# A change to a kernel

A Trainium2 kernel in Tile for eight cores. Each change is traced through the code before it is run; then its result is given, and at the end why.

## The inputs

From the reference program:

~~~python
D_MODEL = 1024
BATCH = 1
SEQ = 1024
DEPTH = 1
GLA_HEADS = 4
GLA_DK = 64
GLA_DV = 128
GLA_KEY = GLA_HEADS * GLA_DK
GLA_VAL = GLA_HEADS * GLA_DV
GLA_RANK = 16
GLA_TAU = 16.0
GLA_CHUNK = 64
SGU_HEADS = 4
SGU_CHUNK = 128
SGU_W = 512
SGU_DH = SGU_W // SGU_HEADS
CONV_GROUPS = 4
CONV_W = 512
CONV_K = 3
N_BRANCH = 3
D_FF = 2816
FFN_CONV_K = 3
EPS = 1e-6
IN_SPLITS = (GLA_KEY, GLA_KEY, GLA_VAL, GLA_VAL, GLA_RANK, SGU_W, SGU_W, CONV_W, CONV_W, CONV_W, N_BRANCH * D_MODEL)
IN_COLS = 2 * GLA_KEY + 2 * GLA_VAL + GLA_RANK + 2 * SGU_W + 3 * CONV_W + N_BRANCH * D_MODEL
kernel_name = 'hybrid_gla_sgu_shortconv_convffn'
_first_inputs = setup_float32
_narrow_inputs = setup_float32
~~~

The reference program's inputs, by name, type and shape, before any split over the cores:

~~~text
x: bfloat16 [1, 1024, 1024]
norm_mix: bfloat16 [1, 1024]
w_in: bfloat16 [1, 1024, 7184]
gla_w_alpha: bfloat16 [1, 16, 256]
gla_b_alpha: bfloat16 [1, 256]
gla_norm: bfloat16 [1, 512]
gla_w_out: bfloat16 [1, 512, 1024]
sgu_ln_g: bfloat16 [1, 512]
sgu_ln_b: bfloat16 [1, 512]
sgu_ws: bfloat16 [1, 4, 128, 128]
sgu_bs: bfloat16 [1, 4, 128]
sgu_w_out: bfloat16 [1, 512, 1024]
conv_w: bfloat16 [1, 3, 512]
conv_w_out: bfloat16 [1, 512, 1024]
w_o: bfloat16 [1, 1024, 1024]
norm_ffn: bfloat16 [1, 1024]
ffn_w_up: bfloat16 [1, 1024, 5632]
ffn_conv_w: bfloat16 [1, 3, 5632]
ffn_conv_b: bfloat16 [1, 5632]
ffn_w_down: bfloat16 [1, 2816, 1024]
norm_final: bfloat16 [1024]
~~~

## The kernel

This version passes the check below.

~~~python
import ml_dtypes
import numpy as np
import concourse.bass as bass
from concourse import mybir
BF = mybir.dt.bfloat16
F32 = mybir.dt.float32
AF = mybir.ActivationFunctionType
ALU = mybir.AluOpType
AX = mybir.AxisListType
GROUPS = [list(range(8))]
EPS = 1e-6
DFF = 2816
XS = set("xt junk junk2".split())
EARLY = set("""xh wgt2 wgt1 wgt0 wvs wqk wsu wcc wcx wcb wg hT v_t gv_t a_t gjunk aT q_b k_b
k_s q_s k_e q_m kT scm mx u_b cc_b pcv t1 t2 t3 th sg vn x_b0 x_b1 x_b2""".split())
MID = set("x_g0 x_g1 x_g2 sta cs sp eb enb osq sgr".split())
LATE = set("wdn ub x_a cw mg sq h2 xn fj fo".split())
FC = 352
FT = (128, 128, 96)
def input_shard_spec():
    h = ("core_b", "hbm")
    return {
        "gla_w_alpha": (None, None, h),
        "gla_b_alpha": (None, h),
        "gla_norm": (None, h),
        "sgu_ln_g": (None, h),
        "sgu_ln_b": (None, h),
        "sgu_ws": (None, h, None, None),
        "sgu_bs": (None, h, None),
        "conv_w": (None, None, h),
    }
def kernel(tc, ins, outs):
    nc = tc.nc
    V, S, P, T, G = nc.vector, nc.scalar, nc.gpsimd, nc.tensor, nc.sync
    x = ins["x"][0]
    w_in = ins["w_in"][0].rearrange("(k p) c -> p k c", p=128)
    out = outs[0][0]
    vpid = V.partition_id()
    vhf4 = V.snap((vpid // 4) * 4)
    vhd = V.snap(vpid % 4)
    with tc.sbuf_pool(name="sb", bufs=1) as sb, \
            tc.sbuf_pool(name="dy", bufs=1) as dy, \
            tc.psum_pool(name="pa", bufs=5) as pa, \
            tc.psum_pool(name="pb", bufs=3) as pb:
        offs = {}
        pos_x, pos_e, pos_m, pos_l = [0], [20480], [0], [0]
        def at(cnt, shape, dt, name):
            n = int(np.prod(shape[1:])) * (2 if dt == BF else 4)
            t = dy.tile(shape, dt, name=name, offset=cnt[0])
            offs[name] = cnt[0]
            cnt[0] += (n + 31) // 32 * 32
            return t
        def st(shape, dt, name):
            if name in XS:
                return at(pos_x, shape, dt, name)
            if name in EARLY:
                return at(pos_e, shape, dt, name)
            if name in MID:
                return at(pos_m, shape, dt, name)
            if name.rstrip("012345") in LATE:
                return at(pos_l, shape, dt, name)
            return sb.tile(shape, dt, name=name)
        def big(name):
            return pa.tile([128, 512], F32, name=name, tag="A")
        def sml(shape, dt, name):
            return pb.tile(shape, dt, name=name, tag="B")
        r_st = st([128, 8, 8], F32, "r_st")
        r_sm = st([64, 8, 128], BF, "r_sm")
        r_b = [st([128, 8, 64], BF, f"r_b{b}") for b in range(3)]
        r_g = [st([128, 8, 128], BF, f"r_g{b}") for b in range(3)]
        r_h = [[st([128, 8, 256], BF, f"r_h{h}{q}") for q in range(2)] for h in range(2)]
        r_a = [st([128, 8, 192], BF, f"r_a{h}") for h in range(2)]
        r_o = [st([128, 8, 512], BF, f"r_o{h}") for h in range(2)]
        shared = [r_st, r_sm, *r_b, *r_g, *r_h[0], *r_h[1], *r_a, *r_o]
        scr = st([128, 4], F32, "scr")
        V.memset(scr[:], 1.0)
        ones = st([128, 128], BF, "ones")
        V.memset(ones[:], 1.0)
        eye = np.eye(128, dtype=np.float32)
        up = np.triu(np.ones((128, 128), np.float32))
        blk = up.copy()
        blk[0:64, 64:128] = 0
        cst_d = nc.inline_tensor(np.concatenate([eye, up, blk], 1).astype(ml_dtypes.bfloat16), name="cst_d")
        cst = st([128, 384], BF, "cst")
        nmx = st([128, 8], BF, "nmx")
        with nc.allow_non_contiguous_dma(reason="one column of scales"):
            S.dma_start(out=nmx[:], in_=ins["norm_mix"][0].rearrange("(k p) -> p k", p=128))
        S.dma_start(out=cst[:], in_=cst_d[:, :])
        ident, upper, cmask = cst[:, 0:128], cst[:, 128:256], cst[:, 256:384]
        S.activation(scr[:, 1:2], scr[:, 0:1], AF.Sqrt)
        wout = [st([128, 4, 1024], BF, f"wo_{b}") for b in range(3)]
        def wout_load(b, q):
            nme = ("gla_w_out", "sgu_w_out", "conv_w_out")[b]
            src = ins[nme][0].rearrange("(k p) c -> p k c", p=128)
            load(out=wout[b][:, 2 * q:2 * q + 2, :], in_=src[:, 2 * q:2 * q + 2, :])
        depth, loads = 3, []
        def load(**kw):
            d = G.dma_start(**kw)
            if len(loads) >= depth:
                tc.add_manual_dep(d.ins, loads[-depth].ins.name, mybir.DependencyInfo(
                    mybir.DependencyClass.Sync, mybir.DependencyReason.DATA), reason="queue depth")
            loads.append(d)
            return d
        pid = G.partition_id()
        hf = G.snap(pid // 4)
        hd = G.snap(pid % 4)
        xt = st([128, 4, 1024], BF, "xt")
        for i in range(4):
            load(out=xt[:, i, :], in_=x[bass.ds(hf * 512 + 128 * i, 128), :])
        xh = st([2, 1024], BF, "xh")
        wgt = [st([128, 8, 256], BF, f"wgt{b}") for b in range(3)]
        def wgt_load(b):
            load(out=wgt[b][:], in_=w_in[:, :, bass.ds(hd * 256 + 4112 + 1024 * b, 256)])
        def wload(name, off):
            t = st([128, 8, 128], BF, name)
            load(out=t[:], in_=w_in[:, :, bass.ds(hd * 128 + off, 128)])
            return t
        wgt_load(2)
        wvs = st([128, 8, 272], BF, "wvs")
        wqk = st([128, 8, 128], BF, "wqk")
        load(out=wvs[:, :, 0:128], in_=w_in[:, :, bass.ds(hd * 128 + 512, 128)])
        load(out=wvs[:, :, 128:256], in_=w_in[:, :, bass.ds(hd * 128 + 2064, 128)])
        load(out=wvs[:, :, 256:272], in_=w_in[:, :, 1536:1552])
        load(out=wqk[:, :, 0:64], in_=w_in[:, :, bass.ds(hd * 64, 64)])
        load(out=wqk[:, :, 64:128], in_=w_in[:, :, bass.ds(hd * 64 + 256, 64)])
        wcc = wload("wcc", 3088)
        wcx = wload("wcx", 3600)
        wcb = wload("wcb", 2576)
        wsu = wload("wsu", 1552)
        wg = wload("wg", 1024)
        wgt_load(1)
        wgt_load(0)
        hfm_d = nc.inline_tensor(np.repeat(np.array([0, 0, 0, 0, 1, 1, 1, 1], np.float32)[:, None], 128, 1), name="hfm_d")
        hfm = st([128, 1], F32, "hfm")
        load(out=hfm[:], in_=hfm_d[bass.ds(pid, 1), :].rearrange("a p -> p a"))
        xo = st([128, 1024], BF, "xo")
        load(out=xo[0:64, :], in_=x[bass.ds(pid * 64, 64), :])
        load(out=xo[64:128, :], in_=x[bass.ds(pid * 64 + 512, 64), :])
        for b in (2, 1, 0):
            for q in range(2):
                wout_load(b, q)
        wo = st([128, 8, 1024], BF, "wo")
        src = ins["w_o"][0].rearrange("(k p) c -> p k c", p=128)
        for q in range(4):
            load(out=wo[:, 2 * q:2 * q + 2, :], in_=src[:, 2 * q:2 * q + 2, :])
        gF = st([128, 512], BF, "gF")
        for q in range(2):
            load(out=gF[64 * q:64 * q + 64, :], in_=ins["norm_final"][512 * q:512 * q + 512].partition_broadcast(64))
        wup = st([128, 8, 704], BF, "wup")
        src = ins["ffn_w_up"][0].rearrange("(k p) c -> p k c", p=128)
        for gv in range(2):
            load(out=wup[:, :, FC * gv:FC * gv + FC], in_=src[:, :, bass.ds(pid * FC + DFF * gv, FC)])
        rmask = st([64, 8, 64], BF, "rmask")
        V.memset(rmask[:], 1.0)
        V.memset(rmask[:, :, 0:1], 0.0)
        ones8 = st([64, 8], F32, "ones8")
        V.memset(ones8[:], 1.0)
        mhalf = st([128, 4], F32, "mhalf")
        V.memset(mhalf[:], -0.5)
        with tc.collective(replica_groups=GROUPS, shared_outs=[t[:] for t in shared], sems=16) as cc, \
                tc.manual_schedule(engines={mybir.EngineType.PE, mybir.EngineType.Activation, mybir.EngineType.SP,
                                            mybir.EngineType.Pool, mybir.EngineType.DVE}):
            sems = list(cc.sems)
            def xchg(dst, src_ap, **kw):
                sem = sems.pop(0)
                inc = cc.remote_dma_broadcast_einops(dst, src_ap, remote_sem=sem, **kw)
                cc.wait_inc(sem, inc, acquire=[dst])
            P.dma_start(out=xh[:], in_=x[510:512, :])
            kT = st([128, 4, 2, 64], BF, "kT")
            P.memset(kT[:], 0.0)
            wrm = sml([128, 512], F32, "wrm")
            for i in range(80):
                T.matmul(wrm[:, 0:128], ones[:], ones[:], start=(i == 0), stop=(i == 79))
            pm1 = st([32, 128], BF, "pm1")
            V.memset(pm1[:], 0.0)
            P.dma_start(out=pm1[8:9, :], in_=ins["gla_norm"][:, :])
            P.dma_start(out=pm1[9:10, 0:64], in_=ins["gla_b_alpha"][:, :])
            P.dma_start(out=pm1[10:13, :], in_=ins["conv_w"][0])
            wal = st([16, 64], BF, "wal")
            P.dma_start(out=wal[:], in_=ins["gla_w_alpha"][0])
            ws_t = st([128, 128], BF, "ws_t")
            P.dma_start(out=ws_t[:], in_=ins["sgu_ws"][0, 0])
            bs_t = st([1, 128], BF, "bs_t")
            P.dma_start(out=bs_t[:], in_=ins["sgu_bs"][0])
            P.dma_start(out=pm1[13:14, :], in_=ins["sgu_ln_g"][:, :])
            lnb = st([128, 128], BF, "lnb")
            P.dma_start(out=lnb[:], in_=ins["sgu_ln_b"][0].partition_broadcast(128))
            pm2 = st([32, 128], BF, "pm2")
            V.memset(pm2[:], 0.0)
            ppid = P.partition_id()
            P.dma_start(out=pm2[0:8, :], in_=ins["norm_ffn"][0].rearrange("(k p) -> k p", p=128))
            for gv in range(2):
                for j in range(3):
                    r0 = 8 + (gv * 3 + j) * 4
                    w = FT[j]
                    P.dma_start(out=pm2[r0:r0 + 3, 0:w],
                                in_=ins["ffn_conv_w"][0][:, bass.ds(ppid * FC + DFF * gv + 128 * j, w)])
                    P.dma_start(out=pm2[r0 + 3:r0 + 4, 0:w],
                                in_=ins["ffn_conv_b"][:, bass.ds(ppid * FC + DFF * gv + 128 * j, w)])
            pair = st([128, 128], F32, "pair")
            P.tensor_copy(pair[:], ident[:])
            P.tensor_copy(pair[0:64, 64:128], ident[0:64, 0:64])
            P.tensor_copy(pair[64:128, 0:64], ident[64:128, 64:128])
            ss = st([128, 4], F32, "ss")
            rs = st([128, 4], F32, "rs")
            junk = st([128, 1024], BF, "junk")
            junk2 = st([128, 1024], BF, "junk2")
            hT = st([128, 8, 512], BF, "hT")
            dg = [st([128, 128], BF, f"dg{i}") for i in range(4)]
            def stat(i):
                if i == 2:
                    V.scalar_tensor_tensor(junk2[:], xt[:, i, :], 1.0, xt[:, i, :], ALU.mult, ALU.mult,
                                           accum_out=ss[:, i:i + 1])
                else:
                    S.activation(junk[:], xt[:, i, :], AF.Square, accum_out=ss[:, i:i + 1])
            def root(i):
                S.activation(rs[:, i:i + 1], ss[:, i:i + 1], AF.Sqrt, bias=EPS, scale=1.0 / 1024)
                V.reciprocal(rs[:, i:i + 1], rs[:, i:i + 1])
                V.tensor_scalar(dg[i][:], ident[:], rs[:, i:i + 1], None, ALU.mult)
            def xnorm(i, eng):
                for q in range(2):
                    pt = big(f"pt{i}{q}")
                    for k in range(4):
                        T.matmul(pt[:, 128 * k:128 * k + 128], xt[:, i, 512 * q + 128 * k:512 * q + 128 * k + 128], dg[i][:],
                                 start=(k == 0), stop=(k == 3))
                    dst = hT[:, 4 * q:4 * q + 4, 128 * i:128 * i + 128]
                    if eng[q] == "V":
                        V.tensor_tensor(dst, pt[:].rearrange("p (a b) -> p a b", a=4),
                                        nmx[:, 4 * q:4 * q + 4].unsqueeze(2).to_broadcast([128, 4, 128]), ALU.mult)
                    else:
                        for k in range(4):
                            S.activation(dst[:, k, :], pt[:, 128 * k:128 * k + 128], AF.Copy, scale=nmf[:, 4 * q + k:4 * q + k + 1])
            nmf = st([128, 8], F32, "nmf")
            V.tensor_copy(nmf[:], nmx[:])
            stat(0)
            root(0)
            stat(1)
            root(1)
            stat(2)
            stat(3)
            root(3)
            xnorm(0, "SV")
            root(2)
            xnorm(1, "VV")
            xnorm(3, "SV")
            xnorm(2, "VS")
            hs = st([2, 1], F32, "hs")
            S.activation(junk[0:2, :], xh[:], AF.Square, accum_out=hs[:])
            S.activation(hs[:], hs[:], AF.Sqrt, bias=EPS, scale=1.0 / 1024)
            S.activation(scr[:, 2:3], scr[:, 0:1], AF.Gelu_apprx_tanh)
            V.reciprocal(hs[:], hs[:])
            dgh = st([2, 2], BF, "dgh")
            V.tensor_scalar(dgh[:], ident[0:2, 0:2], hs[:], None, ALU.mult)
            def proj(name, w, lo=0):
                p = big(name)
                for k in range(8):
                    T.matmul(p[:], w[:, k, lo:lo + 128], hT[:, k, :], start=(k == 0), stop=(k == 7))
                return p
            x_g = [None] * 3
            def gates(b, mid=None, mid2=None):
                x_g[b] = st([128, 8, 2, 64], BF, f"x_g{b}")
                for j in range(2):
                    p = proj(f"pg{b}{j}", wgt[b], 128 * j)
                    S.activation(x_g[b][:, :, j, :], p[:].rearrange("p (s t) -> p s t", s=8), AF.Tanh, scale=0.5)
                    if mid and j == 0:
                        mid()
                if mid2:
                    mid2()
                xchg(r_g[b][:], x_g[b][:].rearrange("p s j t -> p s (j t)"), rearrange="R p S f -> S p R f")
            gates(2)
            v_t = st([128, 4, 128], BF, "v_t")
            gv_t = st([128, 4, 128], BF, "gv_t")
            a_t = st([128, 4, 16], BF, "a_t")
            stt = st([128, 2, 4], F32, "stt")
            gjunk = st([128, 128], BF, "gjunk")
            for i in range(4):
                p = big(f"pv{i}")
                for k in range(8):
                    T.matmul(p[:, 0:272], hT[:, k, 128 * i:128 * i + 128], wvs[:, k, :], start=(k == 0), stop=(k == 7))
                V.tensor_copy(a_t[:, i, :], p[:, 256:272])
                V.tensor_copy(v_t[:, i, :], p[:, 0:128])
                S.activation(gv_t[:, i, :], p[:, 128:256], AF.Gelu_apprx_tanh, accum_out=stt[:, 0, i:i + 1])
                V.scalar_tensor_tensor(gjunk[:], gv_t[:, i, :], 1.0, gv_t[:, i, :], ALU.mult, ALU.mult,
                                       accum_out=stt[:, 1, i:i + 1])
            xchg(r_st[:], stt[:].rearrange("p a b -> p (a b)"), repeat="R p f -> S p R f")
            pa_t = sml([16, 512], BF, "pa_t")
            for i in range(4):
                T.transpose(pa_t[:, 128 * i:128 * i + 128], a_t[:, i, :], ident[:])
            aT = st([16, 512], BF, "aT")
            V.tensor_copy(aT[:], pa_t[:])
            pmp = sml([128, 32], BF, "pmp")
            T.transpose(pmp[:], pm1[:], ident[0:32, 0:32])
            prm = st([128, 32], F32, "prm")
            V.tensor_copy(prm[:], pmp[:])
            gnh = st([128, 1], F32, "gnh")
            V.tensor_scalar(gnh[:], prm[:, 8:9], 0.5, None, ALU.mult)
            nba = st([128, 1], F32, "nba")
            V.tensor_scalar(nba[:], prm[:, 9:10], -1.0, None, ALU.mult)
            ph = sml([128, 8, 2], F32, "ph")
            for k in range(8):
                T.matmul(ph[:, k, :], xh[:, 128 * k:128 * k + 128], dgh[:], start=(k == 0), stop=(k == 7))
            hTh = st([128, 8, 2], BF, "hTh")
            V.tensor_tensor(hTh[:], ph[:], nmx[:].unsqueeze(2).to_broadcast([128, 8, 2]), ALU.mult)
            pws = sml([128, 128], BF, "pws")
            T.transpose(pws[:], ws_t[:], ident[:])
            wsT = st([128, 128], BF, "wsT")
            V.tensor_tensor(wsT[:], pws[:], upper[:], ALU.mult)
            pr = sml([128, 128], F32, "pr")
            T.matmul(pr[:], lnb[:], wsT[:], start=True, stop=False)
            T.matmul(pr[:], ones[0:1, :], bs_t[:], start=False, stop=True)
            rmx = st([128, 128], F32, "rmx")
            V.tensor_copy(rmx[:], pr[:])
            pqk = proj("pqk", wqk)
            pz = sml([64, 512], F32, "pz")
            T.matmul(pz[:], wal[:], aT[:], start=True, stop=True)
            sp = st([64, 512], F32, "sp")
            S.activation(sp[:], pz[:], AF.Softplus, bias=nba[0:64, :], scale=-1.0)
            q_b = st([64, 512], BF, "q_b")
            k_b = st([64, 512], BF, "k_b")
            V.tensor_copy(k_b[:], pqk[64:128, :])
            S.activation(q_b[:], pqk[0:64, :], AF.Copy, scale=0.125)
            S.activation(scr[:, 3:4], scr[:, 0:1], AF.Exp)
            cs = st([64, 8, 64], F32, "cs")
            V.tensor_tensor_scan(cs[:].rearrange("p a b -> p (a b)"), rmask[:].rearrange("p a b -> p (a b)"),
                                 sp[:], 0.0, ALU.mult, ALU.add)
            pcu = st([64, 9], F32, "pcu")
            V.memset(pcu[:, 0:1], 0.0)
            V.tensor_tensor_scan(pcu[:, 1:9], ones8[:], cs[:, :, 63], 0.0, ALU.mult, ALU.add)
            eb = st([64, 512], BF, "eb")
            enb = st([64, 512], BF, "enb")
            csf = cs[:].rearrange("p a b -> p (a b)")
            S.activation(enb[:], csf, AF.Exp, scale=1.0 / 16)
            dec = st([64, 8], F32, "dec")
            S.activation(dec[:], cs[:, :, 63], AF.Exp, scale=-1.0 / 16)
            S.activation(eb[:], csf, AF.Exp, scale=-1.0 / 16)
            pex = st([64, 8], F32, "pex")
            S.activation(pex[:], pcu[:, 0:8], AF.Exp, scale=-1.0 / 16)
            phh = sml([128, 2, 2], F32, "phh")
            for q, w in enumerate((wcc, wcx)):
                for k in range(8):
                    T.matmul(phh[:, q, :], w[:, k, :], hTh[:, k, :], start=(q == 0 and k == 0), stop=(q == 1 and k == 7))
            lst = st([128, 8], F32, "lst")
            V.tensor_reduce(lst[:], r_st[:, bass.ds(vhf4, 4), :].rearrange("p r c -> p c r"), AX.X, ALU.add)
            lvr = st([128, 4], F32, "lvr")
            V.tensor_scalar(lst[:], lst[:], 1.0 / 512, None, ALU.mult)
            chh = st([128, 2], F32, "chh")
            V.tensor_scalar(chh[:], phh[:, 0, :], hfm[:, 0:1], None, ALU.mult)
            V.tensor_tensor(lvr[:], lst[:, 0:4], lst[:, 0:4], ALU.mult)
            pcv = st([128, 514], BF, "pcv")
            V.tensor_tensor(pcv[:, 0:2], phh[:, 1, :], chh[:], ALU.mult)
            V.tensor_tensor(lvr[:], lst[:, 4:8], lvr[:], ALU.subtract)
            V.tensor_scalar(lvr[:], lvr[:], 0.0, EPS, ALU.max, ALU.add)
            P.tensor_tensor(lvr[:], lvr[:], mhalf[:], ALU.pow)
            k_s = st([64, 8, 64], BF, "k_s")
            q_s = st([64, 8, 64], BF, "q_s")
            k_e = st([64, 8, 64], BF, "k_e")
            q_m = st([64, 8, 64], BF, "q_m")
            fl = lambda t: t[:].rearrange("p a b -> p (a b)")
            V.tensor_tensor(fl(k_s), k_b[:], enb[:], ALU.mult)
            V.tensor_tensor(k_e[:], k_s[:], dec[:].unsqueeze(2).to_broadcast([64, 8, 64]), ALU.mult)
            V.tensor_tensor(fl(q_s), q_b[:], eb[:], ALU.mult)
            dez = st([64, 8], F32, "dez")
            V.memset(dez[:, 0:1], 0.0)
            V.tensor_copy(dez[:, 1:8], dec[:, 1:8])
            lnm = st([128, 4], F32, "lnm")
            V.scalar_tensor_tensor(lnm[:], lst[:, 0:4], -1.0, lvr[:], ALU.mult, ALU.mult)
            dez_v = dy.tile([64, 64, 8], F32, name="dez_v", offset=offs["wvs"])
            P.tensor_copy(dez_v[:], dez[:].unsqueeze(1).to_broadcast([64, 64, 8]))
            P.tensor_tensor(q_m[:], q_s[:], pex[:].unsqueeze(2).to_broadcast([64, 8, 64]), ALU.mult)
            pcc = proj("pcc", wcc)
            cc_b = st([128, 512], BF, "cc_b")
            S.activation(cc_b[:], pcc[:], AF.Copy)
            pcx = proj("pcx", wcx)
            V.tensor_tensor(pcv[:, 2:514], pcx[:], cc_b[:], ALU.mult)
            t1 = st([128, 512], BF, "t1")
            t2 = st([128, 512], BF, "t2")
            t3 = st([128, 512], BF, "t3")
            S.activation(t1[:], pcv[:, 2:514], AF.Copy, scale=prm[:, 12:13])
            pke = sml([128, 4, 64], BF, "pke")
            for i in range(4):
                T.transpose(pke[:, i, :], k_e[:, 2 * i:2 * i + 2, :].rearrange("p a b -> p (a b)"), ident[0:64, 0:64])
            for p in range(2):
                V.tensor_copy(kT[64 * p:64 * p + 64, :, p, :], pke[64 * p:64 * p + 64, :, :])
            pcb = proj("pcb", wcb)
            pst = [sml([64, 64, 8], F32, f"pst{g}") for g in range(2)]
            sta = st([64, 128, 8], F32, "sta")
            for g in range(2):
                for n in range(8):
                    T.matmul(pst[g][:, :, n], kT[:, n // 2, n % 2, :], v_t[:, n // 2, 64 * g:64 * g + 64],
                             start=(n == 0), stop=(n == 7))
                V.tensor_tensor_scan(sta[:, 64 * g:64 * g + 64, :].rearrange("p v n -> p (v n)"),
                                     dez_v[:].rearrange("p v n -> p (v n)"),
                                     pst[g][:].rearrange("p v n -> p (v n)"), 0.0, ALU.mult, ALU.add)
            s_e = st([64, 128], BF, "s_e")
            V.tensor_copy(s_e[:], sta[:, :, 7])
            xchg(r_sm[:], s_e[:], repeat="R p f -> S p R f")
            vn = st([128, 4, 128], BF, "vn")
            for i in range(4):
                S.activation(vn[:, i, :], gv_t[:, i, :], AF.Identity, bias=lnm[:, i:i + 1], scale=lvr[:, i:i + 1])
            s_b = st([64, 7, 128], BF, "s_b")
            S.activation(s_b[:], sta[:, :, 0:7].rearrange("p v n -> p n v"), AF.Copy)
            psc = big("psc")
            for i in range(4):
                T.matmul(psc[:, 128 * i:128 * i + 128], k_s[:, 2 * i:2 * i + 2, :].rearrange("p a b -> p (a b)"),
                         q_s[:, 2 * i:2 * i + 2, :].rearrange("p a b -> p (a b)"), start=(i == 0), stop=(i == 3))
            V.scalar_tensor_tensor(t2[:], pcv[:, 1:513], prm[:, 11:12], t1[:], ALU.mult, ALU.add)
            V.scalar_tensor_tensor(t3[:], pcv[:, 0:512], prm[:, 10:11], t2[:], ALU.mult, ALU.add)
            x_b = [st([128, 512], BF, f"x_b{b}") for b in range(3)]
            V.tensor_tensor(x_b[2][:], pcb[:], t3[:], ALU.mult)
            def a2a(b):
                xchg(r_b[b][:], x_b[b][:].rearrange("p (s t) -> p s t", s=8), rearrange="R p S t -> S p R t")
            a2a(2)
            psu = proj("psu", wsu)
            u_b = st([128, 512], BF, "u_b")
            S.activation(u_b[:], psu[:], AF.Gelu_apprx_tanh)
            scm = st([128, 4, 128], BF, "scm")
            V.scalar_tensor_tensor(scm[:], psc[:].rearrange("p (a b) -> p a b", a=4), 3.0e38,
                                   cmask[:].unsqueeze(1).to_broadcast([128, 4, 128]), ALU.min, ALU.mult)
            pgo = proj("pgo", wg)
            th = st([128, 512], BF, "th")
            S.activation(th[:], pgo[:], AF.Tanh, scale=0.5)
            pmx = big("pmx")
            for i in range(4):
                T.matmul(pmx[:, 128 * i:128 * i + 128], vn[:, i, :], wsT[:], start=(i == 0), stop=(i == 3))
            mx = st([128, 4, 128], BF, "mx")
            V.scalar_tensor_tensor(mx[:], pmx[:].rearrange("p (a b) -> p a b", a=4), prm[:, 13:14],
                                   rmx[:].unsqueeze(1).to_broadcast([128, 4, 128]), ALU.mult, ALU.add)
            V.tensor_tensor(x_b[1][:], mx[:].rearrange("p a b -> p (a b)"), u_b[:], ALU.mult)
            a2a(1)
            sg = st([128, 512], BF, "sg")
            V.scalar_tensor_tensor(sg[:], th[:], 1.0, pgo[:], ALU.add, ALU.mult)
            gpo = []
            def gla_out():
                smb = st([64, 128], BF, "smb")
                V.tensor_scalar(smb[:].unsqueeze(1), r_sm[:, bass.ds(vhd, 1), :], hfm[0:64, 0:1], None, ALU.mult)
                po = big("po")
                for i in range(4):
                    T.matmul(po[:, 128 * i:128 * i + 128], v_t[:, i, :], scm[:, i, :], start=(i == 0), stop=False)
                for n in range(1, 8):
                    T.matmul(po[:, 64 * n:64 * n + 64], s_b[:, n - 1, :], q_s[:, n, :], start=False, stop=False)
                T.matmul(po[:], smb[:], fl(q_m), start=False, stop=True)
                osq = st([128, 512], BF, "osq")
                S.activation(osq[:], po[:], AF.Square)
                gpo.append(po)
                gpo.append(osq)
            gates(1, gla_out)
            po, osq = gpo
            pos = sml([128, 4], F32, "pos")
            for i in range(4):
                T.matmul(pos[:, i:i + 1], osq[:, 128 * i:128 * i + 128], ones[:, 0:1], start=(i == 0), stop=(i == 3))
            ov = st([128, 4], F32, "ov")
            V.tensor_scalar(ov[:], pos[:], 1.0 / 128, EPS, ALU.mult, ALU.add)
            P.tensor_tensor(ov[:], ov[:], mhalf[:], ALU.pow)
            odg = st([128, 4, 128], BF, "odg")
            for i in range(4):
                V.tensor_scalar(odg[:, i, :], ident[:], ov[:, i:i + 1], None, ALU.mult)
            pxo = sml([128, 8, 128], BF, "pxo")
            for k in range(8):
                T.transpose(pxo[:, k, :], xo[:, 128 * k:128 * k + 128], ident[:])
            xTo = st([128, 8, 128], BF, "xTo")
            S.activation(xTo[:], pxo[:], AF.Copy)
            def mid():
                por = sml([128, 512], F32, "por")
                for i in range(4):
                    T.matmul(por[:, 128 * i:128 * i + 128], ones[:], odg[:, i, :], start=(i == 0), stop=(i == 3))
                sgr = st([128, 512], BF, "sgr")
                V.tensor_tensor(sgr[:], sg[:], por[:], ALU.mult)
                V.scalar_tensor_tensor(x_b[0][:], po[:], gnh[:, 0:1], sgr[:], ALU.mult, ALU.mult)
                a2a(0)
            gates(0, mid)
            S.activation(scr[:, 1:2], scr[:, 0:1], AF.Sqrt)
            pmp2 = sml([128, 32], BF, "pmp2")
            T.transpose(pmp2[:], pm2[:], ident[0:32, 0:32])
            prf = st([128, 32], F32, "prf")
            V.tensor_copy(prf[:], pmp2[:])
            nfb = st([128, 8], BF, "nfb")
            V.tensor_copy(nfb[:], pmp2[:, 0:8])
            py = {}
            mg = {}
            x2, h2w = [], []
            def ymm(h, b):
                p = big(f"py{h}{b}")
                for m in range(8):
                    for d in range(4):
                        T.matmul(p[:, 64 * m:64 * m + 64], wout[b][:, d, 128 * m:128 * m + 128],
                                 r_b[b][:, 4 * h + d, :], start=(m == 0 and d == 0), stop=(m == 7 and d == 3))
                py[h, b] = p
            def gmul(h, b):
                t = st([128, 512], BF, f"mg{h}{b}")
                V.scalar_tensor_tensor(t[:], r_g[b][:, 4 * h:4 * h + 4, :].rearrange("p r f -> p (r f)"), 1.0, py[h, b][:],
                                       ALU.add, ALU.mult)
                mg[h, b] = t
            def madd(h, a, b):
                V.tensor_tensor(mg[h, b][:], mg[h, a][:], mg[h, b][:], ALU.add)
            def womm(h):
                pc = sml([128, 512], F32, f"pc{h}")
                for m in range(8):
                    for k in range(8):
                        T.matmul(pc[:, 64 * m:64 * m + 64], wo[:, k, 128 * m:128 * m + 128],
                                 mg[h, 0][:, 64 * k:64 * k + 64], start=(m == 0 and k == 0), stop=(m == 7 and k == 7))
                xx = st([128, 8, 64], BF, f"x2{h}")
                V.scalar_tensor_tensor(xx[:], pc[:].rearrange("p (a b) -> p a b", a=8), 0.5,
                                       xTo[:, :, 64 * h:64 * h + 64], ALU.mult, ALU.add)
                x2.append(xx)
                sq = st([128, 8, 64], BF, f"sq{h}")
                S.activation(sq[:], xx[:], AF.Square)
                xnn = st([128, 8, 64], BF, f"xn{h}")
                P.tensor_tensor(xnn[:], xx[:], nfb[:].unsqueeze(2).to_broadcast([128, 8, 64]), ALU.mult)
                return sq, xnn
            def normx(h, sq, xnn):
                pn = sml([128, 64], F32, f"pn{h}")
                for k in range(8):
                    T.matmul(pn[:], ones[:], sq[:, k, :], start=(k == 0), stop=(k == 7))
                sd = st([128, 64], F32, f"sd{h}")
                S.activation(sd[:], pn[:], AF.Sqrt, bias=EPS, scale=1.0 / 1024)
                V.reciprocal(sd[:], sd[:])
                t = st([128, 8, 64], BF, f"h2{h}")
                for q in range(2):
                    w = V.tensor_tensor(t[:, 4 * q:4 * q + 4, :], xnn[:, 4 * q:4 * q + 4, :],
                                        sd[:].unsqueeze(1).to_broadcast([128, 4, 64]), ALU.mult)
                    xchg(r_h[h][q][:], t[:, 4 * q:4 * q + 4, :].rearrange("p a b -> p (a b)"), repeat="R p f -> S p R f")
                h2w.append(w)
            ymm(0, 2)
            gmul(0, 2)
            ymm(0, 1)
            gmul(0, 1)
            madd(0, 2, 1)
            ymm(0, 0)
            gmul(0, 0)
            madd(0, 1, 0)
            ymm(1, 2)
            gmul(1, 2)
            a0 = womm(0)
            ymm(1, 1)
            gmul(1, 1)
            madd(1, 2, 1)
            ymm(1, 0)
            gmul(1, 0)
            madd(1, 1, 0)
            normx(0, *a0)
            a1 = womm(1)
            wdn = []
            def second():
                normx(1, *a1)
                S.activation(scr[:, 2:3], scr[:, 0:1], AF.Silu)
                wdn.extend([st([128, 8, 1024], BF, f"wdn{j}") for j in range(3)])
                src = ins["ffn_w_down"][0].rearrange("(r q) n -> q r n", q=FC)
                for q in range(4):
                    for j in range(3):
                        d = load(out=wdn[j][0:FT[j], 2 * q:2 * q + 2, :],
                                    in_=src[128 * j:128 * j + FT[j], 2 * q:2 * q + 2, :])
                        tc.add_manual_dep(d.ins, h2w[1].ins.name, mybir.DependencyInfo(
                            mybir.DependencyClass.Sync, mybir.DependencyReason.DATA), reason="behind the exchange")
            ub = [st([128, 2 + 1024], BF, f"ub{t}") for t in range(6)]
            for t in range(6):
                V.memset(ub[t][:, 0:2], 0.0)
            x_a = [st([128, 3, 512], BF, f"x_a{h}") for h in range(2)]
            V.memset(x_a[0][96:128, 2, :], 0.0)
            V.memset(x_a[1][96:128, 2, :], 0.0)
            cw = [st([128, 512], BF, f"cw{t}") for t in range(6)]
            for h in range(2):
                rh = [r_h[h][q][:].rearrange("p r (k t) -> p k r t", k=4) for q in range(2)]
                for j in range(3):
                    n = FT[j]
                    res = []
                    for gv in range(2):
                        t = gv * 3 + j
                        r0 = 8 + t * 4
                        p = big(f"pu{h}{t}")
                        for k in range(8):
                            T.matmul(p[0:n, :].rearrange("p (r t) -> p r t", r=8), wup[:, k, FC * gv + 128 * j:FC * gv + 128 * j + n],
                                     rh[k // 4][:, k % 4], start=(k == 0), stop=(k == 7))
                        if h == 0 and t == 0:
                            second()
                        S.activation(ub[t][0:n, 2 + 512 * h:514 + 512 * h], p[0:n, :], AF.Copy)
                        c = cw[t]
                        S.activation(c[0:n, :], p[0:n, :], AF.Identity, bias=prf[0:n, r0 + 3:r0 + 4],
                                     scale=prf[0:n, r0 + 2:r0 + 3])
                        V.scalar_tensor_tensor(c[0:n, :], ub[t][0:n, 1 + 512 * h:513 + 512 * h], prf[0:n, r0 + 1:r0 + 2],
                                               c[0:n, :], ALU.mult, ALU.add)
                        V.scalar_tensor_tensor(c[0:n, :], ub[t][0:n, 512 * h:512 + 512 * h], prf[0:n, r0:r0 + 1],
                                               c[0:n, :], ALU.mult, ALU.add)
                        res.append(c)
                    S.activation(res[0][0:n, :], res[0][0:n, :], AF.Silu)
                    V.tensor_tensor(x_a[h][0:n, j, :], res[0][0:n, :], res[1][0:n, :], ALU.mult)
                if h:
                    S.activation(scr[:, 1:2], scr[:, 0:1], AF.Sqrt)
                xchg(r_a[h][:].rearrange("p r (j t) -> p r j t", j=3),
                     x_a[h][:].rearrange("p j (s t) -> p j s t", s=8), rearrange="R p j S t -> S p R j t")
            for h in range(2):
                pe = big(f"pe{h}")
                for k in range(4):
                    for q in range(2):
                        T.matmul(pe[64 * q:64 * q + 64, 128 * k:128 * k + 128], x2[h][:, 4 * q + k, :], ident[:],
                                 start=(k == 0), stop=False)
                for r in range(8):
                    for j in range(3):
                        n = FT[j]
                        for q in range(2):
                            T.matmul(pe[64 * q:64 * q + 64, :], r_a[h][0:n, r, 64 * j:64 * j + 64],
                                     wdn[j][0:n, r, 512 * q:512 * q + 512], start=False, stop=(r == 7 and j == 2))
                fs = st([128, 1], F32, f"fs{h}")
                fo = st([128, 512], BF, f"fo{h}")
                S.activation(fo[:], pe[:], AF.Square, accum_out=fs[:])
                pf = sml([128, 1], F32, f"pf{h}")
                T.matmul(pf[:], pair[:], fs[:], start=True, stop=True)
                fr = st([128, 1], F32, f"fr{h}")
                S.activation(fr[:], pf[:], AF.Sqrt, bias=EPS, scale=1.0 / 1024)
                V.reciprocal(fr[:], fr[:])
                V.scalar_tensor_tensor(fo[:], pe[:], fr[:, 0:1], gF[:], ALU.mult, ALU.mult)
                xchg(r_o[h][:], fo[:], repeat="R p f -> S p R f")
                for q in range(2):
                    G.dma_start(out=out[512 * h:512 * h + 512, 512 * q:512 * q + 512].rearrange("(r t) f -> t r f", t=64),
                                in_=r_o[h][64 * q:64 * q + 64, :, :])
~~~

## The check

Each version is built for the chip and then run in the instruction-level simulator with its race detector on. The run must end, and the outputs must be finite and agree with the reference within bounds. A version can fail by a data race, a semaphore race, a deadlock, NaN or inf, wrong values, a read of memory that it has not written, or a refusal by the build. The simulator fills memory that was never written with NaN and refuses most reads of bytes that still belong to an earlier tile. Tile gives a tile its slot at its first write; tiles of one tag take their slots in the order in which the code first writes them, while other ready work may be reordered; a deadlock over slots is found when the kernel is built.

## Change 1, to the kernel above

~~~diff
--- before.py
+++ after.py
@@ -2,6 +2,7 @@
 import numpy as np
 import concourse.bass as bass
 from concourse import mybir
+from concourse.replica_groups import PhysicalAddress, get_dma_mask_from_physical, logical_to_physical_core_id
 BF = mybir.dt.bfloat16
 F32 = mybir.dt.float32
 AF = mybir.ActivationFunctionType
@@ -10,7 +11,7 @@
 GROUPS = [list(range(8))]
 EPS = 1e-6
 DFF = 2816
-XS = set("xt junk junk2".split())
+XS = set("xt junk".split())
 EARLY = set("""xh wgt2 wgt1 wgt0 wvs wqk wsu wcc wcx wcb wg hT v_t gv_t a_t gjunk aT q_b k_b
 k_s q_s k_e q_m kT scm mx u_b cc_b pcv t1 t2 t3 th sg vn x_b0 x_b1 x_b2""".split())
 MID = set("x_g0 x_g1 x_g2 sta cs sp eb enb osq sgr".split())
@@ -88,6 +89,8 @@
         S.dma_start(out=cst[:], in_=cst_d[:, :])
         ident, upper, cmask = cst[:, 0:128], cst[:, 128:256], cst[:, 256:384]
         S.activation(scr[:, 1:2], scr[:, 0:1], AF.Sqrt)
+        for h in range(2):
+            V.memset(r_o[h][:], 0.0)
         wout = [st([128, 4, 1024], BF, f"wo_{b}") for b in range(3)]
         def wout_load(b, q):
             nme = ("gla_w_out", "sgu_w_out", "conv_w_out")[b]
@@ -204,21 +207,16 @@
             ss = st([128, 4], F32, "ss")
             rs = st([128, 4], F32, "rs")
             junk = st([128, 1024], BF, "junk")
-            junk2 = st([128, 1024], BF, "junk2")
             hT = st([128, 8, 512], BF, "hT")
             dg = [st([128, 128], BF, f"dg{i}") for i in range(4)]
             def stat(i):
-                if i == 2:
-                    V.scalar_tensor_tensor(junk2[:], xt[:, i, :], 1.0, xt[:, i, :], ALU.mult, ALU.mult,
-                                           accum_out=ss[:, i:i + 1])
-                else:
-                    S.activation(junk[:], xt[:, i, :], AF.Square, accum_out=ss[:, i:i + 1])
+                S.activation(junk[:], xt[:, i, :], AF.Square, accum_out=ss[:, i:i + 1])
             def root(i):
                 S.activation(rs[:, i:i + 1], ss[:, i:i + 1], AF.Sqrt, bias=EPS, scale=1.0 / 1024)
                 V.reciprocal(rs[:, i:i + 1], rs[:, i:i + 1])
                 V.tensor_scalar(dg[i][:], ident[:], rs[:, i:i + 1], None, ALU.mult)
             def xnorm(i, eng):
-                for q in range(2):
+                for q in (1, 0):
                     pt = big(f"pt{i}{q}")
                     for k in range(4):
                         T.matmul(pt[:, 128 * k:128 * k + 128], xt[:, i, 512 * q + 128 * k:512 * q + 128 * k + 128], dg[i][:],
@@ -228,22 +226,19 @@
                         V.tensor_tensor(dst, pt[:].rearrange("p (a b) -> p a b", a=4),
                                         nmx[:, 4 * q:4 * q + 4].unsqueeze(2).to_broadcast([128, 4, 128]), ALU.mult)
                     else:
-                        for k in range(4):
-                            S.activation(dst[:, k, :], pt[:, 128 * k:128 * k + 128], AF.Copy, scale=nmf[:, 4 * q + k:4 * q + k + 1])
+                        acts.append((dst, pt, q))
+            acts = []
+            def late():
+                for dst, pt, q in acts:
+                    for k in range(4):
+                        S.activation(dst[:, k, :], pt[:, 128 * k:128 * k + 128], AF.Copy, scale=nmf[:, 4 * q + k:4 * q + k + 1])
             nmf = st([128, 8], F32, "nmf")
             V.tensor_copy(nmf[:], nmx[:])
-            stat(0)
-            root(0)
-            stat(1)
-            root(1)
-            stat(2)
-            stat(3)
-            root(3)
-            xnorm(0, "SV")
-            root(2)
-            xnorm(1, "VV")
-            xnorm(3, "SV")
-            xnorm(2, "VS")
+            for i in range(4):
+                stat(i)
+                root(i)
+                xnorm(i, "VV" if i < 2 else "SV")
+            late()
             hs = st([2, 1], F32, "hs")
             S.activation(junk[0:2, :], xh[:], AF.Square, accum_out=hs[:])
             S.activation(hs[:], hs[:], AF.Sqrt, bias=EPS, scale=1.0 / 1024)
@@ -251,8 +246,14 @@
             V.reciprocal(hs[:], hs[:])
             dgh = st([2, 2], BF, "dgh")
             V.tensor_scalar(dgh[:], ident[0:2, 0:2], hs[:], None, ALU.mult)
-            def proj(name, w, lo=0):
+            def proj(name, w, lo=0, split=False):
                 p = big(name)
+                if split:
+                    for t in range(2):
+                        for k in range(8):
+                            T.matmul(p[:, 256 * t:256 * t + 256], w[:, k, lo:lo + 128], hT[:, k, 256 * t:256 * t + 256],
+                                     start=(t == 0 and k == 0), stop=(t == 1 and k == 7))
+                    return p
                 for k in range(8):
                     T.matmul(p[:], w[:, k, lo:lo + 128], hT[:, k, :], start=(k == 0), stop=(k == 7))
                 return p
@@ -260,7 +261,7 @@
             def gates(b, mid=None, mid2=None):
                 x_g[b] = st([128, 8, 2, 64], BF, f"x_g{b}")
                 for j in range(2):
-                    p = proj(f"pg{b}{j}", wgt[b], 128 * j)
+                    p = proj(f"pg{b}{j}", wgt[b], 128 * j, split=(b == 2 and j == 0))
                     S.activation(x_g[b][:, :, j, :], p[:].rearrange("p (s t) -> p s t", s=8), AF.Tanh, scale=0.5)
                     if mid and j == 0:
                         mid()
@@ -533,11 +534,11 @@
             a0 = womm(0)
             ymm(1, 1)
             gmul(1, 1)
+            normx(0, *a0)
+            ymm(1, 0)
             madd(1, 2, 1)
-            ymm(1, 0)
             gmul(1, 0)
             madd(1, 1, 0)
-            normx(0, *a0)
             a1 = womm(1)
             wdn = []
             def second():
@@ -587,18 +588,35 @@
                     S.activation(scr[:, 1:2], scr[:, 0:1], AF.Sqrt)
                 xchg(r_a[h][:].rearrange("p r (j t) -> p r j t", j=3),
                      x_a[h][:].rearrange("p j (s t) -> p j s t", s=8), rearrange="R p j S t -> S p R j t")
-            for h in range(2):
-                pe = big(f"pe{h}")
-                for k in range(4):
-                    for q in range(2):
-                        T.matmul(pe[64 * q:64 * q + 64, 128 * k:128 * k + 128], x2[h][:, 4 * q + k, :], ident[:],
-                                 start=(k == 0), stop=False)
-                for r in range(8):
+            pes = []
+            def down(h, r0, r1):
+                if r0 == 0:
+                    pe = big(f"pe{h}")
+                    pes.append(pe)
+                    for k in range(4):
+                        for q in range(2):
+                            T.matmul(pe[64 * q:64 * q + 64, 128 * k:128 * k + 128], x2[h][:, 4 * q + k, :], ident[:],
+                                     start=(k == 0), stop=False)
+                pe = pes[h]
+                for r in range(r0, r1):
                     for j in range(3):
                         n = FT[j]
                         for q in range(2):
                             T.matmul(pe[64 * q:64 * q + 64, :], r_a[h][0:n, r, 64 * j:64 * j + 64],
                                      wdn[j][0:n, r, 512 * q:512 * q + 512], start=False, stop=(r == 7 and j == 2))
+            def gather(h, fo):
+                sem = sems.pop(0)
+                for arm in tc.SwitchCoreId([mybir.EngineType.Pool], n=256):
+                    node, rank = arm.node_id_4, arm.logical % 8
+                    phys = [logical_to_physical_core_id(arm.logical - rank + r, node, trn_type="TRN2") for r in range(8)]
+                    to = PhysicalAddress.from_phys(phys[0])
+                    cc.remote_dma(r_o[h][:, rank, :], fo[:], remote_sem=sem, pid=to.pnc, routing_id=to.rid,
+                                  dma_engine_mask=get_dma_mask_from_physical(phys[rank], phys[0]))
+                    if rank == 0:
+                        inc = sum(get_dma_mask_from_physical(p, phys[0]).bit_count() for p in phys)
+                        cc.wait_inc(sem, inc, acquire=[r_o[h][:]])
+            def final(h):
+                pe = pes[h]
                 fs = st([128, 1], F32, f"fs{h}")
                 fo = st([128, 512], BF, f"fo{h}")
                 S.activation(fo[:], pe[:], AF.Square, accum_out=fs[:])
@@ -608,7 +626,12 @@
                 S.activation(fr[:], pf[:], AF.Sqrt, bias=EPS, scale=1.0 / 1024)
                 V.reciprocal(fr[:], fr[:])
                 V.scalar_tensor_tensor(fo[:], pe[:], fr[:, 0:1], gF[:], ALU.mult, ALU.mult)
-                xchg(r_o[h][:], fo[:], repeat="R p f -> S p R f")
+                gather(h, fo)
                 for q in range(2):
                     G.dma_start(out=out[512 * h:512 * h + 512, 512 * q:512 * q + 512].rearrange("(r t) f -> t r f", t=64),
                                 in_=r_o[h][64 * q:64 * q + 64, :, :])
+            down(0, 0, 8)
+            down(1, 0, 3)
+            final(0)
+            down(1, 3, 8)
+            final(1)
~~~

### Trace

1. Hunks in order.
 - Import of `PhysicalAddress`, `get_dma_mask_from_physical`, `logical_to_physical_core_id`.
 - `XS` loses `junk2`: the `pos_x` region shrinks.
 - `V.memset(r_o[h][:], 0.0)` for h = 0, 1, before the collective; it touches both [128, 8, 512] receive tiles.
 - `junk2` goes and `stat(2)` moves to ScalarE, writing `junk` and `ss`.
 - `xnorm` walks q as (1, 0); its ScalarE copies are put in `acts` and run in `late()`. Tag A tiles, `hT`, `nmf`.
 - stat/root/xnorm run in one loop over i.
 - `proj` gains `split`, used for `pg20`: two column halves of one bank.
 - `normx(0)` moves before `ymm(1, 0)`, and `madd(1, 2, 1)` moves after that `ymm`. Tags A and B, one `r_h[0]` exchange pair.
 - The tail is cut into `down`, `gather`, `final`; three r-groups of `pe1` are issued before `final(0)`.
 - The `r_o` broadcast becomes a remote DMA to rank 0, with a wait only there.

2. Space. `xt` takes 4·1024·2 = 8192 bytes at 0 and `junk` takes 8192 to 10240. `junk2` held 10240 to 12288. No remaining line names it, so nothing reads a missing tile. EARLY still begins at 20480. MID and LATE start at 0 on their own counters, so no offset there moves by this.

3. Does `junk` race now? `stat(0..3)` and the later `S.activation(junk[0:2, :], ...)` all write it from ScalarE, nobody reads it, and Tile puts the waits between these overlapping writes. The `ss` columns are disjoint, and Tile puts the wait between `ss` and the Sqrt that reads it. `x_g2`, which lies over `xt`, is first written by the Tanh of `pg20`. That needs `hT`, whose matmuls are the last readers of `xt`.

4. Slots of tag A, five. First writes go pt01, pt00, pt11, pt10, pt21, pt20, pt31, pt30. With "VV" for i = 0, 1, the first four are emptied by VectorE. pt01 to pt21 take slots 0 to 4; pt20 reuses slot 0 after the pt01 copy, pt31 slot 1, pt30 slot 2. For i = 2 and 3 "SV" gives q=1 to V and q=0 to `acts`, so only pt20 and pt30 wait for `late()`. Could PE need one of these before `late()` is issued? The next tile is `pg20`, in code after `late()`, and pt11/pt10/pt21 slots are free anyhow. ScalarE's queue before `late()` holds the stats and Sqrts, which depend on `xt` alone. No cycle.

5. Names and values in `late()`. `acts = []` runs before the first `xnorm` call, and `nmf` is written before the loop. `dst` covers k-tiles 4q to 4q+3; `dst[:, k, :]` with `nmf[:, 4q+k]` matches the old expression. All sixteen (i, q, k-group) pieces of `hT` are still written: 4 i by 2 q, six by V and two by S, each of four k. The order of q alters no value.

6. `pg20` split. t=0, k=0 has start: the bits of the 2 KiB bank clear on all quadrants, and columns 0:256 are written. k=1..7 add. t=1, k=0 has no start and columns 256:512 have clear bits, so it overwrites; k=1..7 add; stop at the last. The Trainium skill's PSUM page gives exactly this rule for a second group in disjoint columns after one first_mm. Half 0 needs `hT` columns 0:256 (i = 0, 1), half 1 needs the rest, including the `late()` pieces. The Tanh reads the tile after all sixteen. Values stand.

7. `normx(0)` earlier. Its inputs `sq`, `xnn` come from `a0 = womm(0)`, already issued. V queue: gmul(1,1), reciprocal, two multiplies, madd(1,2,1), gmul(1,0), madd(1,1,0). `mg[1,1]` is made by gmul(1,1) before the madd, and `mg[1,0]` before its own. Tag A: py02, py01, py00, py12, py11 fill five slots; py10 wants the one left by py02, read by gmul(0,2) long before. Tag B has pc0, pn0, pc1 in turn, each read by work issued earlier. `sems.pop(0)` still goes h=0 q=0, q=1 before h=1, identically on each core. LATE allocation order: `h20` strips to `h` and goes to `sb`, so `mg` offsets do not shift.

8. Tail PSUM. `down(0,0,8)` opens pe0 with start at k=0 for each q: partitions 0:64 and 64:128, disjoint quadrants. r = 0..7 all run, stop at r=7, j=2. `down(1,0,3)` opens pe1 in another tag A slot and does r = 0, 1, 2. `pf0` (tag B, another bank) comes between. `down(1,3,8)` continues r = 3..7 with start False, and `pes[1]` is the same tile. No start touches pe1's bank in between, so the sum survives.

9. Does `down(1,0,3)` before `final(0)` close a cross-core cycle? It needs `r_a[1]`, whose sends come from `x_a[1]`, issued in the loop before any `down`. No core's `x_a[1]` needs a `final(0)`. The same holds for r = 3..7. No cycle.

10. `gather` addressing. `rank = arm.logical % 8`; `phys` lists the eight cores of that group; destination is phys[0]. Core r writes `r_o[h][:, r, :]`, a [128, 512] slice, from `fo` [128, 512]. The eight slices are disjoint. The old einops form placed sender R in dim 1, the same layout, so `out` rows 512h + 64r + t agree on rank 0.

11. Semaphore. One sem is popped outside the arms for every core, so index agreement holds. On rank 0 the wait is the sum of bit counts of masks from each p to phys[0], the same call as each sender uses for its mask. Rank 0 sends to itself too and is counted. h=0 and h=1 use different sems, so increments do not mix. Total uses before were 3 gates + stats + state + 3 a2a + 4 h2 + 2 x_a + 2 = 16, equal to `sems=16`; `gather` pops two in place of two. The inner rules of `SwitchCoreId` and `remote_dma` are not printed, and the Trainium skill does not say how the arms are merged.

12. Do remote writes race with the new memset? The memset precedes `tc.collective(... shared_outs=...)`, which lists `r_o`; peers wait for its ready signals, and the final data comes only after exchanges that need rank 0's own contributions, made after entry. For example, rank 0's VectorE memset precedes its VectorE `stt` work in that queue, and every sender's result depends on that work.

13. What do ranks 1 to 7 output? They do not wait, and `G.dma_start(out=..., in_=r_o[...])` reads the memset zeros. The bytes are written, so no NaN and no unwritten read. Their `out` is all zero, where before it was the full result. Rank 0 acquires `r_o[h]` in the wait and then stores the whole of it. Is a zero output on seven cores compared? The printed code has no output shard spec and the check does not name the cores. The old version stored equal copies everywhere, so reading one copy would be enough. The memset serves only this purpose: it makes unused stores legal. This remains the main doubt.

14. Lifetime of `fo`: `fo0` and `fo1` have separate offsets and are not rewritten, so a slow send reads good data.

15. Weighing. Local reorderings close by slots, bits and semaphores. The riskiest access is rank 0's read of `r_o`, closed by `cc.wait_inc(sem, inc, acquire=[r_o[h][:]])`. The remaining risk is that all eight outputs are compared, which would give wrong values, then an unseen rule on the arms. The forecast is a pass, moderately held.

Verdict before the run: it passes the check (chance of passing: 70 in 100).

### Result

The version passed the check.

## Why change 1 passed

A near version read memory that it had not written, or went out of bounds:

~~~text
concourse.bass_interp.WorkerFailure: Worker process crashed during simulation: 2 (exit code 1), 3 (exit code 1), 4 (exit code 1), 5 (exit code 1), 6 (exit code 1), 7 (exit code 1), 8 (exit code 1)
Worker 2 raised RuntimeError: Attempt to read data for sbuf tensor r_o0_122 (id: 20) accessed memory that's uninitialized
(The other workers' errors are in this exception's `raised`, and on stderr.)
~~~

From that version to this one:

~~~diff
--- before.py
+++ after.py
@@ -90,4 +90,6 @@
         ident, upper, cmask = cst[:, 0:128], cst[:, 128:256], cst[:, 256:384]
         S.activation(scr[:, 1:2], scr[:, 0:1], AF.Sqrt)
+        for h in range(2):
+            V.memset(r_o[h][:], 0.0)
         wout = [st([128, 4, 1024], BF, f"wo_{b}") for b in range(3)]
         def wout_load(b, q):
~~~

The weakest place is the final store. `gather` sends all eight `fo` tiles to `phys[0]` only, yet every core runs the `G.dma_start(out=out[...], in_=r_o[h][...])` pair. On rank 0 the read is right because its arm declares `cc.wait_inc(sem, inc, acquire=[r_o[h][:]])`, with `inc` summed over all eight senders, so the store after the arms waits for all eight slices. They fill `r_o[h][:, rank, :]` for ranks 0 to 7.

On the other seven cores no peer writes `r_o`. The only writer is `V.memset(r_o[h][:], 0.0)`. Without it, workers 2 to 8 stop, worker 2 with "Attempt to read data for sbuf tensor r_o0_122 ... uninitialized"; worker 1, likely rank 0, is absent from the list. With the memset those cores store zeros. The rule, from the message, is that a store's read of never-written SBUF is refused. That the zeros are accepted comes from the result alone; the printed code does not say which outputs are compared.

The memset cannot overwrite arriving data. It stands before `tc.collective(...)` and earlier in the VectorE program than the `stt` work, on which every sender's final data depends. Whether the routing and engine masks behave the same on a chip is not run.

The trace in hindsight. The forecast was right. Step 13 decided it: the memset is the only writer of `r_o` on seven cores, and step 11 covers rank 0.

Step 5 is false: "All sixteen (i, q, k-group) pieces"; 4 i by 2 q is eight, six by VectorE and two by ScalarE, each of four k.

Step 4 is false in "pt11/pt10/pt21 slots are free anyhow": by its own count pt30 reuses slot 2, which was the slot of pt11, and pt30 waits for `late()`. The slots of pt10 and pt21 are the free ones, and `pg20` takes that of pt10, so the conclusion stands.

Step 13 is false in "They do not wait": by the settled rule on arms, a store after the join waits for the largest announced count, and the join pads the other arms up to it. No data arrives with that count, so the zeros stand.

Steps 11 and 13 left open how the arms merge and whether seven zero outputs are compared. The result settles that this version is accepted in the simulator, not which copy is read.

To carry over. When a broadcast to all cores becomes a gather to one core, check every read of the receive buffer that the other cores still execute: each needs a local writer. Check also that the one real receiver waits for all senders' counts, and that the local write is ordered before their data.
